# A change to a kernel

A Trainium2 kernel in raw Bass. Each change is traced through the code before it is run; then its result is given, and at the end why.

## The inputs

From the reference program:

~~~python
D_MODEL = 1024
BATCH = 1
SEQ = 1024
DEPTH = 1
CHUNK = 64
POOL_WIDTH = D_MODEL // 2
POOL_WINDOWS = (2, 4, 8, 16)
N_POOL_GROUPS = len(POOL_WINDOWS)
POOL_GROUP = POOL_WIDTH // N_POOL_GROUPS
SB_WIDTH = D_MODEL - POOL_WIDTH
SB_HEAD_DIM = 64
SB_HEADS = SB_WIDTH // SB_HEAD_DIM
Q_BLOCK = 128
D_FF = 4 * D_MODEL
PLE_DIM = 256
IN_WIDTH = POOL_WIDTH + 3 * SB_WIDTH
EPS = 1e-6
MLA_HEADS = 8
MLA_Q_RANK = 384
MLA_KV_RANK = 256
MLA_NOPE = 64
MLA_ROPE = 32
MLA_V = 64
MLA_SCALE = 1.0 / math.sqrt(MLA_NOPE + MLA_ROPE)
ROPE_THETA = 10000.0
FOX_HEADS = 8
FOX_DIM = 64
FOX_SCALE = 1.0 / math.sqrt(FOX_DIM)
D_FF_2 = 2816
CONV_WIDTH = 3
BLOCK_Q = 128
N_ADA = 6
IN_SPLITS = (
    MLA_Q_RANK,
    MLA_KV_RANK,
    MLA_ROPE,
    FOX_HEADS * FOX_DIM,
    FOX_HEADS * FOX_DIM,
    FOX_HEADS * FOX_DIM,
    FOX_HEADS,
    D_MODEL,
    D_MODEL,
)
D_IN = sum(IN_SPLITS)
IN_OFFSETS = tuple(int(v) for v in np.cumsum(IN_SPLITS)[:-1])
_drawn_inputs = setup_inputs
def setup_inputs(seed=0):
    out = dict(first_inputs(seed))
    for name, value in second_inputs(seed + 1).items():
        if name != "x":
            out[name + "_2"] = value
    return out
def setup_inputs(seed=0):
    import zlib
    import numpy as np
    out = dict(_drawn_inputs(seed))
    spreads = {}
    factors = {'g_ple': 3.617,
     'b_ada_2': 8.0,
     'norm_mix_g_2': 8.0,
     'q_norm_g_2': 8.0,
     'w_uq_2': 6.013,
     'kv_norm_g_2': 8.0,
     'b_forget_2': 2.967,
     'norm_ffn_g_2': 3.495,
     'conv_b_2': 23.165}
    for name, (base, spread) in spreads.items():
        noise = np.random.default_rng([zlib.crc32(name.encode()), seed]).standard_normal(out[name].shape)
        drawn = base * np.exp(spread * noise) if base else spread * noise
        out[name] = __import__('jax').numpy.asarray(drawn.astype(out[name].dtype))
    for name, factor in factors.items():
        out[name] = (out[name] * factor).astype(out[name].dtype)
    return out
~~~

## The kernel

This version passes the check below. Parts that the changes do not touch are left out, as marked.

~~~python
from contextlib import ExitStack, contextmanager
import concourse.bass as bass
from concourse import mybir
F32 = mybir.dt.float32
F32R = mybir.dt.float32r
I32 = mybir.dt.int32
ALU = mybir.AluOpType
ACT = mybir.ActivationFunctionType
AX = mybir.AxisListType.X
P = 128
S = 1024
D = 1024
KD = D // P
HALF = 512
# ... lines 15 to 18 left out
HD = 64
# ... lines 20 to 24 left out
W_AT, W_TOTAL = {}, 0
# ... lines 26 to 30 left out
    at = 0
# ... lines 32 to 40 left out
STICK = [(p, c, j) for p in range(4) for c in range(4) for j in range(2 * c + 1, -1, -1)]
STICK_Q = 256
EXP_LN_TABLES = 6
class Flag:
    def __init__(self, sem, base=0):
        self.sem = sem
        self.base = base
    def at(self, n):
        return self.sem, self.base + n
# ... lines 50 to 62 left out
def _program(nc, ctx, wall, wada, x_t, p_t, c_row, cols1, cols2, b_ada, pos, consts, out):
# ... lines 64 to 66 left out
    KB = 1024
    W0 = 16512
    MAIN = W0 + 24 * KB
    TEMP = MAIN + 160 * KB
    SMALL = TEMP + 20 * KB
    def slots(name, first, n, dt=F32, shape=None):
        return nc.alloc_sbuf_tensor_at(name, shape or [P, n, S], dt, offset=MAIN + first * 4 * KB)
    def temp(name, first, n=1, dt=F32, shape=None):
        return nc.alloc_sbuf_tensor_at(name, shape or [P, n, S], dt, offset=TEMP + first * 4 * KB)
# ... lines 76 to 83 left out
    ident = small("ident", P, F32R)
    neg_ones = small("neg_ones", P, F32R)
    neg_tri = small("neg_tri", P, F32R)
    mask = small("mask", P, F32R)
# ... lines 88 to 96 left out
    ps = ctx.enter_context(nc.psum_tensor("ps", [P, 8, HALF], F32))
    def pair(n):
        return ps[:, 2 * n:2 * n + 2, :].rearrange("p b n -> p (b n)")
    def sem(name):
        return ctx.enter_context(nc.semaphore(name))
    w_landed = [sem("w_landed_0"), sem("w_landed_1")]
    w_split = sem("w_split")
    w_used = sem("w_used")
    flags, counted = [], []
    counts = (10, 18)
    def F(name):
        flags.append(Flag(sem(name), START))
        return flags[-1]
# ... lines 110 to 113 left out
    tile_lo = F("tile_lo")
    square_ready = F("square_ready")
    square_added = F("square_added")
    stat_full = F("stat_full")
    mean_ready = F("mean_ready")
    rstd_ready = F("rstd_ready")
    loaded = F("loaded")
    stored = F("stored")
    dve_step = F("dve_step")
    act_step = F("act_step")
    residual_ready = F("residual_ready")
    evac = F("evac")
    z_full, l_done, sp_done, sph_done, spl_done = (F(n) for n in ("z_full", "l_done", "sp_done", "sph_done", "spl_done"))
    sum_done, suml_done, sumh_done = F("sum_done"), F("suml_done"), F("sumh_done")
    c_full, a_done, ah_done, al_done, pv_done = F("c_full"), F("a_done"), F("ah_done"), F("al_done"), F("pv_done")
    o_free, q_split, v_split = F("o_free"), F("q_split"), F("v_split")
    score_full, max_done, exp_done, p_ready = F("score_full"), F("max_done"), F("exp_done"), F("p_ready")
    pos_ready, rope_stored = F("pos_ready"), F("rope_stored")
    acc_zero, emb_ready = F("acc_zero"), F("emb_ready")
    top_done, inverse_done = F("top_done"), F("inverse_done")
    k_in_ready, k_hi, q_hi, v_hi = F("k_in_ready"), F("k_hi"), F("q_hi"), F("v_hi")
    k_split, forget_q = F("k_split"), F("forget_q")
    turn_full, forget_rows = F("turn_full"), [F("forget_rows_0"), F("forget_rows_1")]
    gate_stored = [F("gate_stored_0"), F("gate_stored_1")]
    gates_in = [F("gates_in_0"), F("gates_in_1")]
    ada_landed = [sem("ada_landed_0"), sem("ada_landed_1")]
    x_landed = [sem(f"x_landed_{k}") for k in range(8)]
    cols_landed = sem("cols_landed")
# ... lines 142 to 147 stand in the diff
        load = mybir.InstLoadActFuncSet(name=nc.get_next_instruction_name(), act_func_set_id=EXP_LN_TABLES)
        nc.scalar.add_instruction(load)
    def load_weights(sp, g0, n):
        first, last = g0 + 3, min(g0 + n + 3, W_TOTAL)
        def load(b, slot):
            sp.wait_ge(w_split, 2 * (b - 1))
            sp.dma_start(w_raw[:, slot, :], at_row(wall, b)).then_inc(w_landed[slot], 16)
        pairs = (last - first) // 2
        if pairs > 1:
            with sp.Fori(0, pairs) as i:
                for u in range(2):
                    load(i * 2 + (first + u), (first + u) % 2)
            first += 2 * pairs
        for b in range(first, last):
            load(b, b % 2)
    def split_weights(pool, g0, n):
        first, last = g0 + 1, min(g0 + n + 1, W_TOTAL)
        def split(b, slot, landed):
            pool.wait_ge(w_landed[slot], landed)
            pool.wait_ge(w_used, b + 1)
            nc.gpsimd.tensor_tensor(w_hi[:, slot, :], w_raw[:, slot, :], one.to_broadcast([P, S]),
# ... lines 169 to 172 left out
        pairs = (last - first) // 2
# ... lines 174 to 193 left out
    def use_block(pe, b, slot, nk, per_block, x_hi, x_lo, k0, job, bank_job, ring):
        pe.wait_ge(w_split, b * 2 + 2)
        for m in range(per_block):
            pe.wait_ge(*pair_free.at(job + (m - ring + 1)))
            last = product(pe, slot, m * nk, nk, x_hi, x_lo, k0, 2 * ((bank_job + m) % ring))
            last.then_inc(tile_full.sem if m < per_block - 1 else w_used, 1)
    def first_two(pe, g0, nk, x_hi, x_lo, job, x_flag, x_from=0):
# ... lines 201 to 203 left out
        for k in range(nk):
            pe.wait_ge(*x_flag.at(x_from + k + 1))
            for u in range(2):
# ... lines 207 to 211 left out
                if k == nk - 1:
                    last.then_inc(w_used, 1)
# ... lines 214 to 225 left out
    def wait_tile(eng, b, per_block, m, tiles_before):
        if m == per_block - 1:
            eng.wait_ge(w_used, b + 3)
# ... lines 229 to 248 left out
    def act_squares(act, src, k0, n, added0=0, ready0=0):
# ... lines 250 to 287 left out
    def dve_apply(dve, src, k0, n, gain, lo_out, hi_out, o0, shift=None, done=0):
        def lo(k):
# ... lines 290 to 294 left out
            else:
                nc.vector.scalar_tensor_tensor(
                    out=lo_out[:, o0 + k, :], in0=tmp[:, k % 2, :], scalar=shift(k),
                    in1=hi_out[:, o0 + k, :].bitcast(F32), op0=ALU.add, op1=ALU.subtract
                ).then_inc(tile_lo.sem, 1)
        for k in range(n):
            if k >= 2:
                dve.wait_ge(*tile_lo.at(done + k - 1))
            nc.vector.scalar_tensor_tensor(out=tmp[:, k % 2, :], in0=src[:, k0 + k, :], scalar=gain(k),
                                           in1=rstd[:, 0, :], op0=ALU.mult, op1=ALU.mult
                                           ).then_inc(tile_tmp.sem, 1)
            if k:
                lo(k - 1)
        lo(n - 1)
    def act_apply(act, n, hi_out, o0, shift=None, done=0):
        for k in range(n):
            act.wait_ge(*tile_tmp.at(done + k + 1))
            nc.scalar.activation(hi_out[:, o0 + k, :], tmp[:, k % 2, :], ACT.Identity,
                                 bias=0.0 if shift is None else shift(k)).then_inc(tile_hi.sem, 1)
    res = slots("residual", 16, 8)
# ... lines 315 to 318 left out
    v_tok1 = temp("v_tokens_1", 0, 4, F32, [P, 8, HALF])
    C1, C2 = (lambda name, k: cols[:, COLS1[name] + k:COLS1[name] + k + 1]), \
             (lambda name, k: cols[:, COLS2[name] + k:COLS2[name] + k + 1])
    cst = slots("constants_in", 24, 1, F32, [P, 6, P])
    rstd_col = small("rstd_columns", 8)
# ... lines 324 to 329 stand in the diff
    win = temp("window_sums", 0, 2)
    dif = temp("pool_difference", 3, 2)
    with nc.Block() as block:
        @block.sync
        def _(sp):
            sp.sem_inc(w_used, 2)
            for f in flags:
                sp.sem_inc(f.sem, START)
    G = W_AT["qkvu"]
# ... lines 339 to 344 stand in the diff
                src = wall[TILE_OF[b], :, :]
            elif b == 12:
                src = wall[W_AT["pool"], :, :]
            elif b < 17:
                src = wall[V1:V1 + 4, :, (b - 13) * 256:(b - 12) * 256].rearrange("m p c -> p m c")
                dst = dst.rearrange("p (m c) -> p m c", m=4)
            else:
                src = wall[b, :, :]
            sp.dma_start(dst, src).then_inc(w_landed[b % 2], 16)
        @block.sync
        def _(sp):
            sp.dma_start(cols[:, 0:N_COLS1], cols1).then_inc(cols_landed, 16)
            load_front(sp, 0)
            for k in range(2):
                sp.dma_start(res[:, k, :], x_t[:, k, :]).then_inc(x_landed[k], 16)
            load_front(sp, 1)
            for k in range(2, 8):
                sp.dma_start(res[:, k, :], x_t[:, k, :]).then_inc(x_landed[k], 16)
            sp.dma_start(cst[:, :, :], consts[:, 0:6 * P].rearrange("p (a b) -> p a b", b=P)
                         ).then_inc(loaded.sem, 16)
            sp.dma_start(inv_count[:, :], consts[:, 6 * P:6 * P + 16]).then_inc(loaded.sem, 16)
            sp.dma_start(ada_bias[:, :], b_ada).then_inc(loaded.sem, 16)
# ... lines 367 to 373 stand in the diff
                pool.wait_ge(w_landed[b % 2], 16 * (b // 2 + 1))
                pool.wait_ge(w_used, b + 1)
                nc.gpsimd.tensor_scalar(w_hi[:, b % 2, :], w_raw[:, b % 2, :], 1.0, 1.0, ALU.mult, ALU.mult
                                        ).then_inc(w_split, 1)
                pool.wait_ge(w_split, b * 2 + 1)
                nc.gpsimd.tensor_tensor(w_lo[:, b % 2, :], w_raw[:, b % 2, :],
                                        w_hi[:, b % 2, :].bitcast(F32), ALU.subtract).then_inc(w_split, 1)
        @block.scalar
        def _(act):
            load_exp_ln()
            act.wait_ge(cols_landed, 16)
            for k in range(8):
                act.wait_ge(x_landed[k], 16)
                nc.scalar.activation(x_hi[:, k, :], res[:, k, :], ACT.Identity, scale=C1("g_mix_pre", k)
# ... lines 388 to 390 left out
                nc.scalar.activation(sq[:, k % 2, :], res[:, k, :], ACT.Square).then_inc(square_ready.sem, 1)
# ... lines 392 to 394 left out
            nc.scalar.activation(rstd[:, 0, :], ln_ms[:, 0, :], ACT.Exp, scale=-0.5).then_inc(rstd_ready.sem, 1)
# ... lines 396 to 398 left out
            nc.scalar.activation(rstd_col[:, :], rstd_col[:, :], ACT.Exp, scale=-0.5).then_inc(rstd_ready.sem, 1)
            for b in range(4, 12):
                hi, s = (q1_hi, HD ** -0.5) if b < 8 else (k1_hi, 1.0)
                act.wait_ge(*pair_free.at(b + 1))
                nc.scalar.activation(hi[:, b % 4, :], raw1[:, TILE_OF[b], :], ACT.Identity, scale=s
                                     ).then_inc(qk_hi_done.sem, 1)
                if b < 8:
                    g = b - 4
                    act.wait_ge(*tile_tmp.at(g + 1))
                    nc.scalar.activation(d_hi[:, g, :], dif[:, g % 2, :], ACT.Identity).then_inc(tile_hi.sem, 1)
            for g in range(4):
                if g < 3:
                    act.wait_ge(*tile_full.at(g + 1))
                else:
                    act.wait_ge(w_used, 12 + 3)
                nc.scalar.activation(y_pool[:, g, :], pair((g + 2) % 4), ACT.Identity, scale=C1("pool_scale", g)
                                     ).then_inc(y_pool_done.sem, 1)
            act.wait_ge(*rstd_ready.at(4))
            for t in range(8):
                if t < 7:
                    act.wait_ge(*v_full.at(t + 1))
                else:
                    act.wait_ge(w_used, 16 + 3)
# ... lines 422 to 424 left out
        def _(pe):
# ... lines 426 to 436 left out
            for g in range(4):
# ... lines 438 to 448 left out
                last.then_inc(w_used if g == 3 else tile_full.sem, 1)
            for i in range(4):
                slot = (13 + i) % 2
                pe.wait_ge(w_split, (13 + i) * 2 + 2)
                for t in range(8):
                    if i == 0 and t % 2 == 0:
                        pe.wait_ge(*y_pool_done.at(t // 2 + 1))
# ... lines 456 to 463 left out
                    if t == 7:
                        last.then_inc(w_used, 1)
# ... lines 466 to 468 left out
        def _(dve):
# ... lines 470 to 482 left out
            dve.wait_ge(*loaded.at(48))
# ... lines 484 to 492 left out
            def pool_group(g):
                nonlocal n
                u = raw1[:, U1 + g, :]
                src = u
                dve.wait_ge(*pair_free.at(g + 1))
                for e in range(g + 1):
                    dst = win[:, e % 2, :]
                    w = 1 << e
                    nc.vector.tensor_copy(dst[:, 0:w], src[:, 0:w]).then_inc(dve_step.sem, 1)
# ... lines 502 to 505 left out
                    src = dst
# ... lines 507 to 513 left out
                nc.vector.tensor_tensor(dif[:, g % 2, 0:w], src[:, 0:w], u[:, 0:w], ALU.subtract
# ... lines 515 to 517 left out
                nc.vector.scalar_tensor_tensor(out=dif[:, g % 2, w:S], in0=src[:, w:S], scalar=1.0 / w,
# ... lines 519 to 523 left out
            def low(b):
                hi, lo, s = (q1_hi, q1_lo, HD ** -0.5) if b < 8 else (k1_hi, k1_lo, 1.0)
                dve.wait_ge(*qk_hi_done.at(b - 3))
                nc.vector.scalar_tensor_tensor(out=lo[:, b % 4, :], in0=raw1[:, TILE_OF[b], :], scalar=s,
                                               in1=hi[:, b % 4, :].bitcast(F32), op0=ALU.mult,
                                               op1=ALU.subtract).then_inc(qk_lo_done.sem, 1)
            for b in range(12):
                wait_tile(dve, b, 1, 0, 0)
                nc.vector.tensor_tensor(raw1[:, TILE_OF[b], :], pair(b % 2), rstd[:, 0, :], ALU.mult
                                        ).then_inc(pair_free.sem, 1)
                if b > 4:
                    low(b - 1)
# ... lines 536 to 545 stand in the diff
        act.wait_ge(*o_free.at(n))
        nc.scalar.activation(o_low[:, 0:HALF], ps[HD:P, 6 + c, :], ACT.Copy).then_inc(evac.sem, 1)
    def o_add(dve, n, h, c, o_out, tile):
        dve.wait_ge(*evac.at(n + 1))
        dst = (o_out[h * HD:(h + 1) * HD, bass.ds(tile, 1), c * HALF:(c + 1) * HALF]
# ... lines 551 to 567 stand in the diff
        return STICK[k][2] == 0
    def on_diagonal(k):
        return STICK[k][2] == 2 * STICK[k][1]
    def columns(k):
        return slice(P if first_of_chunk(k) else 0, STICK_Q)
    def chunk_no(k):
        return 4 * STICK[k][0] + STICK[k][1]
    def sums_to(k):
        return sum(not last_of_chunk(n) for n in range(k + 1))
# ... lines 577 to 588 stand in the diff
                act.wait_ge(*z_full.at(k + 1))
                act.wait_ge(*sp_done.at(k - 3))
                nc.scalar.activation(at(e_buf, k), z_bank(k)[:, :, columns(k)], ACT.Exp).then_inc(e_done.sem, 1)
            def log(k):
                act.wait_ge(*e_done.at(k + 1))
                nc.scalar.activation(at(e_buf, k), at(e_buf, k), ACT.Ln, bias=1.0).then_inc(l_done.sem, 1)
# ... lines 595 to 628 stand in the diff
                dve.wait_ge(*l_done.at(k + 1))
                nc.vector.scalar_tensor_tensor(out=at(sp_buf, k), in0=at(e_buf, k), scalar=SOFTPLUS_TOP,
                                               in1=z_bank(k)[:, :, columns(k)], op0=ALU.min, op1=ALU.max
                                               ).then_inc(sp_done.sem, 1)
            def high(k):
                dve.wait_ge(*sp_done.at(k + 1))
                if k >= 4:
                    if last_of_chunk(k - 4):
                        dve.wait_ge(*c_full.at(k - 3))
                    else:
                        dve.wait_ge(*t_done.at(sums_to(k - 4)))
                nc.vector.tensor_copy(at(sph, k), at(sp_buf, k)).then_inc(sph_done.sem, 1)
            def low(k):
                dve.wait_ge(*sph_done.at(k + 1))
                nc.vector.tensor_tensor(at(spl, k), at(sp_buf, k), at(sph, k).bitcast(F32), ALU.subtract
                                        ).then_inc(spl_done.sem, 1)
# ... lines 645 to 695 stand in the diff
                    return
                pe.wait_ge(*t_copied.at(sums_to(k - 1)))
                for n, t in enumerate((sph, spl)):
                    last = nc.tensor.matmul(t_bank()[:, :, columns(k)], neg_ones[:, :], at(t, k),
                                            start=n == 0 and first_of_chunk(k), stop=True, skip_group_check=True)
                last.then_inc(t_done.sem, 1)
            def values(k):
# ... lines 703 to 727 stand in the diff
    G = W_AT["out1"]
    def mix_squares(act, g0, n, sq0):
        for k in range(n):
            wait_tile(act, g0 + k, 1, 0, 0)
            act.wait_ge(*square_added.at(sq0 + k - 1))
            nc.scalar.activation(sq[:, k % 2, :], pair(k % 2), ACT.Square).then_inc(square_ready.sem, 1)
    def mix_evac(dve, n, dst, sq0, added0):
        for k in range(n):
            dve.wait_ge(*square_ready.at(sq0 + k + 1))
            if k:
                dve.wait_ge(*square_added.at(added0 + k))
                nc.vector.tensor_tensor(msq[:, 0, :], msq[:, 0, :], sq[:, k % 2, :], ALU.add
                                        ).then_inc(square_added.sem, 1)
            else:
                nc.vector.tensor_copy(msq[:, 0, :], sq[:, 0, :]).then_inc(square_added.sem, 1)
            nc.vector.tensor_copy(dst[:, k, :], pair(k % 2)).then_inc(pair_free.sem, 1)
# ... lines 744 to 752 stand in the diff
        def _(pool):
            split_weights(pool, G, 8)
        @block.scalar
        def _(act):
            def square(k):
                if k >= 2:
                    act.wait_ge(*stat_full.at(k - 1))
                nc.scalar.activation(sq[:, k % 2, :], o1[:, k, :], ACT.Square).then_inc(square_ready.sem, 1)
            def pool_hi(g):
                nc.scalar.activation(y_hi[:, g, :], y_pool[:, g, :], ACT.Identity).then_inc(tile_hi.sem, 1)
# ... lines 763 to 768 left out
            for k in range(4):
# ... lines 770 to 772 left out
                nc.scalar.activation(hms[:, k % 2, :], hms[:, k % 2, :], ACT.Exp, scale=-0.5
# ... lines 774 to 777 left out
                nc.scalar.activation(y_hi[:, 4 + k, :], o1[:, k, :], ACT.Identity).then_inc(tile_hi.sem, 1)
# ... lines 779 to 781 left out
        def _(pe):
            for k in range(4):
                pe.wait_ge(*square_ready.at(k + 1))
                if k >= 2:
                    pe.wait_ge(*mean_ready.at(k - 1))
                for c in range(2):
                    last = nc.tensor.matmul(ps[:, 4 + 2 * (k % 2) + c, :], head_ones[:, :],
                                            sq[:, k % 2, c * HALF:(c + 1) * HALF], start=True, stop=True)
                last.then_inc(stat_full.sem, 1)
            dense(pe, G, 8, 8, 1, y_hi, y_lo, x_flag=tile_lo)
# ... lines 792 to 827 left out
    G = W_AT["mlp1"]
# ... lines 829 to 841 left out
    with nc.Block() as block:
        @block.sync
        def _(sp):
            sp.wait_ge(*rstd_ready.at(4))
            sp.wait_ge(*tile_tmp.at(8))
            sp.dma_start(c_act[:, 0, :], c_row).then_inc(loaded.sem, 16)
# ... lines 848 to 853 left out
            first = G + 3
# ... lines 855 to 871 left out
        def _(pool):
            split_weights(pool, G, 64)
        @block.scalar
        def _(act):
# ... lines 876 to 892 left out
            act.wait_ge(*loaded.at(16))
# ... lines 894 to 925 left out
        def _(dve):
# ... lines 927 to 945 left out
            def add_down(b, full, at):
                for u in range(2):
                    for m in range(4):
                        wait_tile(dve, b + u, 4, m, full + 3 * u)
                        nc.vector.tensor_tensor(acc[:, 4 * u + m, :], acc[:, 4 * u + m, :], pair((m + at) % 4),
                                                ALU.add).then_inc(pair_free.sem, 1)
# ... lines 952 to 971 left out
            nc.vector.tensor_tensor(ada[:, :], ada[:, :], ada_bias[:, :], ALU.add).then_inc(ada_read.sem, 1)
# ... lines 973 to 984 left out
    with nc.Block() as block:
        @block.sync
        def _(sp):
            sp.dma_start(p_raw[:, :, :], p_t).then_inc(loaded.sem, 16)
            load_weights(sp, GP, 10)
        @block.gpsimd
        def _(pool):
            split_weights(pool, GP, 10)
        @block.scalar
        def _(act):
            act_squares(act, acc, 0, 8)
            act.wait_ge(*loaded.at(16))
            for k in range(2):
                nc.scalar.activation(p_hi[:, k, :], p_raw[:, k, :], ACT.Identity).then_inc(tile_hi.sem, 1)
            act_rstd(act, 1)
            for k in range(8):
                act.wait_ge(*residual_ready.at(k + 1))
                nc.scalar.activation(x_hi[:, k, :], res[:, k, :], ACT.Identity).then_inc(tile_hi.sem, 1)
# ... lines 1003 to 1019 left out
        def _(pe):
            pe_sum_squares(pe, 8)
            pe.wait_ge(*tile_lo.at(2))
            for u in range(2):
                use_block(pe, GP + u, (GP + u) % 2, 2, 4, p_hi, p_lo, 0, 4 * u, 0, 2)
            first_two(pe, GG, 8, x_hi, x_lo, 8, tile_lo, 2)
            pe_stat(pe, 15)
            dense(pe, GG + 2, 6, 8, 1, x_hi, x_lo, job0=10)
        @block.vector
        def _(dve):
# ... lines 1030 to 1035 left out
            def add_square(k, src, flag, done, added):
# ... lines 1037 to 1041 left out
                else:
                    nc.vector.tensor_copy(msq[:, 0, :], src[:, 0, :]).then_inc(square_added.sem, 1)
# ... lines 1044 to 1092 left out
    G = W_AT["in2"]
# ... lines 1094 to 1100 left out
    with nc.Block() as block:
        @block.sync
        def _(sp):
            sp.dma_start(cols[:, 0:N_COLS2], cols2).then_inc(loaded.sem, 16)
            sp.dma_start(residual_dram, res[:, :, :]).then_inc(stored.sem, 16)
            load_weights(sp, G, 34)
        @block.gpsimd
        def _(pool):
            split_weights(pool, G, 34)
# ... lines 1110 to 1134 left out
        def _(pe):
            pe_stat(pe, 0)
            dense(pe, G, 34, 8, 1, x_hi, x_lo, x_flag=tile_lo)
        @block.vector
        def _(dve):
            dve.wait_ge(*loaded.at(16))
# ... lines 1141 to 1200 left out
        return sum(1 for m, _ in GROUPS if m < n)
# ... lines 1202 to 1206 left out
        last = [m for m in range(-STEPS, n) if prob_slot(m % STEPS) == prob_slot(n % STEPS)][-1]
# ... lines 1208 to 1214 left out
    def softmax_attention(block, scale, prob, vs, act_split, dve_split, pe_ready, operands, o_out, o_tile):
# ... lines 1216 to 1242 left out
        def _(act):
# ... lines 1244 to 1250 left out
            def hi(p, n):
# ... lines 1252 to 1258 left out
            def output(p, n):
                for k in due(n, 1):
                    act.wait_ge(*pv_done.at(p * 4 + (k + 1)))
                    o_copy(act, p * 4 + k, k % 2)
# ... lines 1263 to 1268 left out
        def _(pe):
            def scores(p, n):
# ... lines 1271 to 1275 left out
                for c in range((w + HALF - 1) // HALF):
                    ks = slice(c * HALF, min(w, (c + 1) * HALF))
                    dst = ps[:, 2 * (n % 2) + c, 0:ks.stop - ks.start]
# ... lines 1279 to 1295 left out
            def values(p, n):
                for k in due(n, 0):
                    h, c = k // 2, k % 2
                    hi, lo = (pt_hi, pt_lo) if c else (pt0_hi, pt0_lo)
# ... lines 1300 to 1302 left out
                    pe.wait_ge(*o_free.at(p * 4 + (k - 1)))
# ... lines 1304 to 1312 left out
        def _(dve):
# ... lines 1314 to 1326 left out
            def lo(p, n):
                hi, low = turned_out(n)
                for q, (m, g) in enumerate(GROUPS):
                    if m == n:
                        a, b = 4 * g, min(4 * g + 4, block_of(n) + 1)
                        dve.wait_ge(*tile_hi.at(p * NG + (q + 1)))
                        cs = slice((block_of(n) % 4) * P, (block_of(n) % 4 + 1) * P)
# ... lines 1334 to 1336 left out
            def output(p, n):
                for k in due(n, 1):
                    o_add(dve, p * 4 + k, k // 2, k % 2, o_out, o_tile(p))
# ... lines 1340 to 1360 left out
    with nc.Block() as block:
        @block.sync
        def _(sp):
            sp.dma_start(mask_in[:, :], consts[:, 5 * P:6 * P]).then_inc(loaded.sem, 16)
        @block.scalar
        def _(act):
            load_exp_ln()
            act.wait_ge(*dve_step.at(2))
            nc.scalar.activation(f_l[fr, 0, :], f_x[fr, 0, :], ACT.Abs).then_inc(act_step.sem, 1)
            act.wait_ge(*act_step.at(1))
            nc.scalar.activation(f_l[fr, 0, :], f_l[fr, 0, :], ACT.Exp, scale=-1.0).then_inc(act_step.sem, 1)
            act.wait_ge(*act_step.at(2))
            nc.scalar.activation(f_l[fr, 0, :], f_l[fr, 0, :], ACT.Ln, bias=1.0).then_inc(act_step.sem, 1)
        @block.tensor
        def _(pe):
            for m in range(4):
                if m >= 2:
                    pe.wait_ge(*evac.at(m - 1))
                for b in range(8):
                    last = nc.tensor.transpose(ps[:, 2 * (m % 2) + b // 4, (b % 4) * P:(b % 4 + 1) * P],
                                               raw2[:, FV + m, b * P:(b + 1) * P], ident_f)
                last.then_inc(turn_full.sem, 1)
        @block.vector
        def _(dve):
# ... lines 1385 to 1396 left out
            dve.wait_ge(*loaded.at(16))
# ... lines 1398 to 1421 left out
    with nc.Block() as block:
        @block.sync
        def _(sp):
            for p in range(4):
                for h in range(2):
                    row = p * 2 + (HD + h)
                    for dst, flag, heads, rows in ((k_rest[h], forget_rows[h], 2, ((0, 2), (1, 3))),
                                                   (q_rest, forget_q, 1, ((2, 0), (3, 1)))):
                        if 2 * p + h >= heads:
                            sp.wait_ge(*score_full.at(p * STEPS + 8 * (h - heads + 1)))
                        for at, src in rows:
                            sp.dma_start(dst[HD + at:HD + at + 1, :].bitcast(F32),
                                         f_rows[row:row + 1, src, :].bitcast(F32)).then_inc(flag.sem, 16)
        def act_split(act, p, n):
# ... lines 1436 to 1444 left out
            if q is not None:
# ... lines 1446 to 1448 left out
                for dst in (q_both[h * HD:(h + 1) * HD, :], q_rest[0:HD, :]):
                    nc.scalar.activation(dst, at_tile(raw2[h * HD:(h + 1) * HD, :, :], m + FQ), ACT.Copy,
                                         scale=HD ** -0.5).then_inc(q_hi.sem, 1)
            if n == 0:
                act.wait_ge(*pv_done.at(p * 4))
                nc.scalar.activation(vs2[:, :, :, 0:HD], v_pair(v_tok2, p), ACT.Copy).then_inc(v_hi.sem, 1)
# ... lines 1455 to 1499 left out
    with nc.Block() as block:
        @block.sync
        def _(sp):
            sp.dma_start(rope[:, :, :], rope_dram).then_inc(loaded.sem, 16)
            load_weights(sp, GQ, 6)
        @block.gpsimd
        def _(pool):
            split_weights(pool, GQ, 6)
        @block.scalar
        def _(act):
            act_squares(act, raw2, CQ, 3)
            act_rstd(act, 1)
            act_apply(act, 3, cx_hi, 0)
            act.wait_ge(*tile_lo.at(3))
            for k in range(2):
                nc.scalar.activation(sq[:, k, :], raw2[:, CKV + k, :], ACT.Square).then_inc(square_ready.sem, 1)
            act_rstd(act, 2)
            act_apply(act, 2, cx_hi, 3, done=3)
            for h in range(8):
                wait_tile(act, GQ + h // 2, 2, h % 2, h // 2)
                nc.scalar.activation(qm[0:HD, h, :], pair(h % 2)[0:HD, :], ACT.Copy).then_inc(act_step.sem, 1)
        @block.tensor
        def _(pe):
            pe_stat(pe, 3)
            pe_stat(pe, 5)
            dense(pe, GQ, 4, 3, 2, cx_hi, cx_lo, x_flag=tile_lo)
            pe.wait_ge(*tile_lo.at(5))
            for u in range(2):
                use_block(pe, GK + u, (GK + u) % 2, 2, 4, cx_hi, cx_lo, 3, 8 + 4 * u, 0, 2)
            for m in range(4):
                pe.wait_ge(*pair_free.at(16 + m - 1))
                for b in range(8):
                    last = nc.tensor.transpose(ps[:, 2 * (m % 2) + b // 4, (b % 4) * P:(b % 4 + 1) * P],
                                               vt[:, m, b * P:(b + 1) * P], ident_f)
                last.then_inc(turn_full.sem, 1)
        @block.vector
        def _(dve):
# ... lines 1537 to 1545 left out
            dve.wait_ge(*loaded.at(16))
# ... lines 1547 to 1583 left out
        def _(act):
            act.wait_ge(*dve_step.at(3))
            for h in range(2):
                nc.scalar.activation(m_kh[h][HD:HD + ROPE, 0, :], r_k[HD:HD + ROPE, 0, :], ACT.Identity
                                     ).then_inc(act_step.sem, 1)
        @block.vector
        def _(dve):
            rows = slice(HD, HD + ROPE)
            nc.vector.tensor_tensor(r_k[rows, 0, :], raw2[0:ROPE, KRF, :], rope_cos[0:ROPE, 0, :], ALU.mult
                                    ).then_inc(dve_step.sem, 1)
            nc.vector.tensor_tensor(k_in[rows, 0, :], raw2[ROPE:2 * ROPE, KRF, :], rope_sin[ROPE:2 * ROPE, 0, :],
                                    ALU.mult).then_inc(dve_step.sem, 1)
            dve.wait_ge(*dve_step.at(2))
            nc.vector.tensor_tensor(r_k[rows, 0, :], r_k[rows, 0, :], k_in[rows, 0, :], ALU.add
                                    ).then_inc(dve_step.sem, 1)
            for h in range(2):
                dve.wait_ge(*act_step.at(h + 1))
                nc.vector.tensor_tensor(m_kl[h][rows, 0, :], r_k[rows, 0, :], m_kh[h][rows, 0, :].bitcast(F32),
                                        ALU.subtract).then_inc(dve_step.sem, 1)
    act_step.close(2)
    dve_step.close(5)
    with nc.Block() as block:
        def act_split3(act, p, n):
            k, q = heads_due(p, n)
            if k is not None and not (isinstance(p, int) and p == 3 and n == 11):
# ... lines 1609 to 1615 left out
                nc.scalar.activation(m_kh[h][0:HD, 0, :], k_in[0:HD, 0, :], ACT.Copy).then_inc(k_hi.sem, 1)
# ... lines 1617 to 1622 left out
            if n == 0:
                act.wait_ge(*pv_done.at(p * 4))
                nc.scalar.activation(vs3[:, :, :, 0:HD], v_pair(v_tok3, p), ACT.Copy).then_inc(v_hi.sem, 1)
        def dve_split3(dve, p, n):
            k, q = heads_due(p, n)
            if k is not None and not (isinstance(p, int) and p == 3 and n == 11):
                m, h = k
                dve.wait_ge(*k_hi.at(m * 2 + (h + 1)))
                nc.vector.tensor_tensor(m_kl[h][0:HD, 0, :], k_in[0:HD, 0, :],
                                        m_kh[h][0:HD, 0, :].bitcast(F32), ALU.subtract).then_inc(k_split.sem, 1)
# ... lines 1633 to 1658 left out
    G = W_AT["o2"]
# ... lines 1660 to 1664 left out
    with nc.Block() as block:
        @block.sync
        def _(sp):
            sp.wait_ge(*tile_lo.at(4))
            for i in range(2):
                load_gates(sp, i)
            load_weights(sp, G, 8)
        @block.gpsimd
        def _(pool):
            split_weights(pool, G, 8)
        @block.scalar
        def _(act):
            for k in range(4):
                nc.scalar.activation(om_hi[:, k, :], qm[:, 2 * k, :], ACT.Identity).then_inc(tile_hi.sem, 1)
            for k in range(4):
                nc.scalar.activation(of_hi[:, k, :], raw2[:, FQ + k, :], ACT.Identity).then_inc(tile_hi.sem, 1)
            for m in range(8):
                act.wait_ge(*tile_tmp.at(m + 1))
                nc.scalar.activation(y2_hi[:, m, :], y_t[:, m % 2, :], ACT.Identity).then_inc(tile_hi.sem, 1)
                if m in (1, 3):
                    load_gates(act, 2 + m // 2)
        @block.tensor
        def _(pe):
            pe.wait_ge(*tile_lo.at(8))
            for i in range(4):
                for q, (a, b) in enumerate(((om_hi, om_lo), (of_hi, of_lo))):
                    use_block(pe, G + 2 * i + q, (G + q) % 2, 4, 2, a, b, 0, 4 * i + 2 * q, 2 * q, 4)
        @block.vector
        def _(dve):
            for k in range(8):
                dve.wait_ge(*tile_hi.at(k + 1))
                src, hi, lo = ((qm[:, 2 * k, :], om_hi, om_lo) if k < 4 else
# ... lines 1697 to 1720 left out
    G = W_AT["out2"]
    with nc.Block() as block:
        @block.sync
        def _(sp):
            sp.dma_start(res2[:, :, :], residual_dram).then_inc(loaded.sem, 16)
            load_weights(sp, G, 8)
            sp.wait_ge(*loaded.at(16))
        @block.gpsimd
        def _(pool):
            split_weights(pool, G, 8)
        @block.tensor
        def _(pe):
            dense(pe, G, 8, 8, 1, y2_hi, y2_lo)
        @block.scalar
        def _(act):
            for k in range(8):
                act.wait_ge(*pair_free.at(k + 1))
                if k >= 2:
                    act.wait_ge(*square_added.at(k - 1))
                nc.scalar.activation(sq[:, k % 2, :], res2[:, k, :], ACT.Square).then_inc(square_ready.sem, 1)
        @block.vector
        def _(dve):
# ... lines 1743 to 1750 left out
            dve.wait_ge(*loaded.at(16))
# ... lines 1752 to 1765 left out
    G = W_AT["mlp2"]
# ... lines 1767 to 1769 left out
    with nc.Block() as block:
        @block.sync
        def _(sp):
            load_weights(sp, G, 66)
        @block.gpsimd
        def _(pool):
            split_weights(pool, G, 66)
# ... lines 1777 to 1837 left out
        def _(dve):
# ... lines 1839 to 1846 left out
            def hidden(b, buf, tile0, n):
                for t in range(2):
                    for half in range(2):
                        dve.wait_ge(*evac.at(n * 2 + (2 * t + half + 1)))
                        y, z = conv_y[:, half, :], pair(2 * t + half)
                        nc.vector.scalar_tensor_tensor(
                            out=y[:, 1:S], in0=z[:, 0:S - 1],
                            scalar=at_col(tile0 + (t + conv_col("conv1", half, 0))), in1=y[:, 1:S],
                            op0=ALU.mult, op1=ALU.add).then_inc(dve_step.sem, 1)
                        dve.wait_ge(*pair_free_up(n, t, half))
                        nc.vector.scalar_tensor_tensor(
                            out=y[:, 2:S], in0=z[:, 0:S - 2],
                            scalar=at_col(tile0 + (t + conv_col("conv0", half, 0))), in1=y[:, 2:S],
                            op0=ALU.mult, op1=ALU.add).then_inc(pair_free.sem, 1)
# ... lines 1861 to 1883 left out
        def _(act):
            act_square_residual(act, res2, 0, 0)
            act_rstd(act, 1)
        @block.tensor
        def _(pe):
            pe_sum_squares(pe, 8)
        @block.vector
        def _(dve):
            for k in range(8):
                nc.vector.scalar_tensor_tensor(out=res2[:, k, :], in0=acc2[:, k, :], scalar=ada_col(5, k),
                                               in1=res2[:, k, :], op0=ALU.mult, op1=ALU.add
                                               ).then_inc(residual_ready.sem, 1)
            dve_mean(dve, 1, -1.0 / D)
            dve.wait_ge(*rstd_ready.at(2))
            for k in range(8):
                nc.vector.scalar_tensor_tensor(out=final[:, k, :], in0=res2[:, k, :],
                                               scalar=C2("norm_final", k), in1=rstd[:, 0, :],
                                               op0=ALU.mult, op1=ALU.mult).then_inc(tile_tmp.sem, 1)
        @block.sync
        def _(sp):
            for k in range(8):
                sp.wait_ge(*tile_tmp.at(k + 1))
                sp.dma_start(out[:, k, :], final[:, k, :]).then_inc(stored.sem, 16)
            sp.wait_ge(*stored.at(128))
def kernel(**inputs):
# ... lines 1909 to 1980 left out
    x_t = a["x"][0].T.reshape(KD, P, S).transpose(1, 0, 2)
# ... lines 1982 to 1996 left out
~~~

## The check

Each version is built for the chip and then run in the instruction-level simulator with its race detector on. The run must end, and the outputs must be finite and agree with the reference within bounds. A version can fail by a data race, a semaphore race, a deadlock, NaN or inf, wrong values, a read of memory that it has not written, or a refusal by the build. The simulator fills memory that was never written with NaN and refuses most reads of bytes that still belong to an earlier tile. The race detector takes semaphore waits and drains, with what follows from them, as order. Queue order serves between TensorE's matmuls and transposes, except in the row-tile case below; on another engine it does not order a compute instruction's write after an earlier compute instruction's read, whatever the distance. It also counts as data races, when nothing orders them, two engines on one PSUM bank and 32-partition quadrant, reads included; two matmuls from different row tiles of one tiling mode into one bank and quadrant; and two Pool instructions in which different Q7 cores both read or both write the same 16 partitions, the cores being counted from each operand's start partition. A wait on an engine's compute instruction covers its earlier compute instructions. Most reads of SBUF or PSUM bytes last written under another tensor's name are refused, padding included.

## Change 1, to the kernel above

~~~diff
--- before.py
+++ after.py
@@ -142,6 +142,7 @@
     v_full, v_copied = F("v_full"), F("v_copied")
     qk_hi_done, qk_lo_done = F("qk_hi_done"), F("qk_lo_done")
     e_done, t_done, t_copied, t_added = (F(n) for n in ("e_done", "t_done", "t_copied", "t_added"))
+    t_zeroed, q_spread, q_zeroed = F("t_zeroed"), F("q_spread"), F("q_zeroed")
     y_pool_done = F("y_pool_done")
     ada_used, ada_full, ada_read = F("ada_used"), F("ada_full"), F("ada_read")
     def load_exp_ln():
@@ -324,6 +325,8 @@
     y_hi, y_lo = x_hi, x_lo
     q1_hi, q1_lo = slots("stick_q_hi", 16, 4, F32R), slots("stick_q_lo", 24, 4, F32R)
     k1_hi, k1_lo = slots("stick_k_hi", 36, 4, F32R), slots("stick_k_lo", 28, 4, F32R)
+    q_wide = [tuple(slots(f"stick_q_{part}_{n}", first + 2 * i, 2, F32R, [P, 4, 2, STICK_Q])
+                    for i, part in enumerate(("hi", "lo"))) for n, first in enumerate((32, 12))]
     y_pool = slots("pool_out", 20, 4)
     d_hi = slots("pool_d_hi", 20, 4, F32R)
     d_lo = slots("pool_d_lo", 32, 4, F32R)
@@ -339,6 +342,12 @@
     TILE_OF = [U1 + m for m in range(4)] + [Q1 + m for m in range(4)] + [K1 + m for m in range(4)]
     V_BANK = [(t + 4) % 8 for t in range(8)]
     with nc.Block() as block:
+        def spread_q(sp, p):
+            for src, dst in zip((q1_hi, q1_lo), q_wide[p % 2]):
+                for h in range(2):
+                    r = slice(h * HD, (h + 1) * HD)
+                    sp.dma_start(dst[r, :, h, :].bitcast(F32), src[r, p, :].bitcast(F32).rearrange("q (c n) -> q c n", c=4)
+                                 ).then_inc(q_spread.sem, 16)
         def load_front(sp, b):
             dst = w_raw[:, b % 2, :]
             if b < 12:
@@ -367,7 +376,11 @@
             for b in range(2, 20):
                 sp.wait_ge(w_split, 2 * (b - 1))
                 load_front(sp, b)
+                if b == 16:
+                    sp.wait_ge(*q_zeroed.at(2))
+                    spread_q(sp, 0)
             sp.wait_ge(*loaded.at(48))
+            sp.wait_ge(*q_spread.at(64))
         @block.gpsimd
         def _(pool):
             for b in range(18):
@@ -536,10 +549,13 @@
                 if 4 <= b < 8:
                     pool_group(b - 4)
             low(11)
+            dve.wait_ge(w_used, 12 + 3)
+            for t in q_wide[0]:
+                nc.vector.memset(t[:, :, :, :].bitcast(F32), 0.0).then_inc(q_zeroed.sem, 1)
     for f, n in ((square_ready, 8), (square_added, 8), (stat_full, 2), (mean_ready, 2), (rstd_ready, 4),
                  (tile_tmp, 4), (tile_hi, 12), (tile_lo, 12), (pair_free, 12), (loaded, 48),
                  (dve_step, 5 + 2 * (1 + 2 + 3 + 4) + 8), (v_full, 7), (v_copied, 8), (tile_full, 3),
-                 (y_pool_done, 4), (qk_hi_done, 8), (qk_lo_done, 8)):
+                 (y_pool_done, 4), (qk_hi_done, 8), (qk_lo_done, 8), (q_zeroed, 2)):
         f.close(n)
     o_low = temp("stick_o_low", 4, 1, F32, [HD, HALF])
     def o_copy(act, n, c):
@@ -551,17 +567,21 @@
                .rearrange("q o n -> q (o n)"))
         nc.vector.tensor_tensor(dst, ps[0:HD, 6 + c, :], o_low[:, 0:HALF], ALU.add
                                 ).then_inc(o_free.sem, 1)
-    def stick_ring(name, first, dt=F32):
-        return slots(name, first, 2, dt, [P, 4, 2, STICK_Q])
-    e_buf = stick_ring("stick_l", 0)
-    sp_buf = stick_ring("stick_sp", 2)
+    ring_at = [MAIN]
+    def stick_ring(name, n, dt=F32):
+        at = ring_at[0]
+        ring_at[0] += n * 2 * STICK_Q * 4
+        assert ring_at[0] <= MAIN + 12 * 4 * KB
+        return nc.alloc_sbuf_tensor_at(name, [P, n, 2, STICK_Q], dt, offset=at)
+    e_buf = stick_ring("stick_l", 4)
+    sp_buf = stick_ring("stick_sp", 3)
     sph = stick_ring("stick_sp_hi", 4, F32R)
-    spl = stick_ring("stick_sp_lo", 6, F32R)
-    a_buf = stick_ring("stick_a", 8)
-    t_sb = slots("stick_later", 10, 1, F32, [P, 2, 2, STICK_Q])
-    o1 = slots("stick_o", 12, 4)
+    spl = stick_ring("stick_sp_lo", 4, F32R)
+    a_buf = stick_ring("stick_a", 4)
+    t_sb = stick_ring("stick_later", 3)
+    o1 = slots("stick_o", 16, 4)
     NS = len(STICK)
-    Z_RING, T_BANK, O_BANK = 3, 6, 7
+    Z_RING, T_BANK, O_BANK = 5, 5, 6
     def first_of_chunk(k):
         return STICK[k][2] == 2 * STICK[k][1] + 1
     def last_of_chunk(k):
@@ -577,12 +597,34 @@
     def adds_to(k):
         return sum(not first_of_chunk(n) for n in range(k + 1))
     def z_bank(k):
-        return ps[:, 2 * (k % Z_RING):2 * (k % Z_RING) + 2, 0:STICK_Q]
+        return ps[:, k % Z_RING, :].rearrange("p (h n) -> p h n", h=2)
+    def last_of_pair(p):
+        return sum(STICK[k][0] <= p for k in range(NS))
+    def freed(k):
+        if k < 0:
+            return a_done.at(0)
+        return a_done.at(k + 1) if first_of_chunk(k) else t_added.at(adds_to(k))
+    def later_of(k):
+        return t_sb[:, 2 if first_of_chunk(k) else k % 2, :, :]
     def t_bank():
         return ps[:, T_BANK, :].rearrange("p (h n) -> p h n", h=2)
     def at(buf, k, cs=None):
-        return buf[:, k % 4, :, cs or columns(k)]
+        return buf[:, k % buf.shape[1], :, cs or columns(k)]
     with nc.Block() as block:
+        @block.sync
+        def _(sp):
+            for p in range(1, 4):
+                if p == 1:
+                    sp.wait_ge(*q_zeroed.at(2))
+                else:
+                    sp.wait_ge(*z_full.at(last_of_pair(p - 2)))
+                    sp.wait_ge(*q_spread.at(64 * p))
+                spread_q(sp, p)
+            sp.wait_ge(*q_spread.at(256))
+        @block.gpsimd
+        def _(pool):
+            for t in q_wide[1]:
+                nc.gpsimd.memset(t[:, :, :, :].bitcast(F32), 0.0).then_inc(q_zeroed.sem, 1)
         @block.scalar
         def _(act):
             def exp(k):
@@ -595,34 +637,28 @@
             def copy_later(k):
                 if last_of_chunk(k):
                     return
-                n = sums_to(k)
-                act.wait_ge(*t_done.at(n))
-                act.wait_ge(*t_added.at(n - 2))
-                nc.scalar.activation(t_sb[:, n % 2, :, columns(k)], t_bank()[:, :, columns(k)], ACT.Identity
+                act.wait_ge(*t_done.at(sums_to(k)))
+                act.wait_ge(*t_added.at(adds_to(k - 1)))
+                nc.scalar.activation(later_of(k)[:, :, columns(k)], t_bank()[:, :, columns(k)], ACT.Identity
                                      ).then_inc(t_copied.sem, 1)
             def probability(k):
                 if first_of_chunk(k):
                     act.wait_ge(*c_full.at(k + 1))
                     act.wait_ge(*pv_done.at(k - 3))
                     nc.scalar.activation(at(a_buf, k), z_bank(k)[:, :, columns(k)], ACT.Exp).then_inc(a_done.sem, 1)
-                elif on_diagonal(k):
-                    new, old = slice(0, P), slice(P, STICK_Q)
-                    act.wait_ge(*t_added.at(adds_to(k)))
-                    nc.scalar.activation(at(a_buf, k, new), z_bank(k)[:, :, new], ACT.Exp)
-                    nc.scalar.activation(at(a_buf, k, old), at(a_buf, k, old), ACT.Exp).then_inc(a_done.sem, 1)
                 else:
                     act.wait_ge(*t_added.at(adds_to(k)))
                     nc.scalar.activation(at(a_buf, k), at(a_buf, k), ACT.Exp).then_inc(a_done.sem, 1)
             load_exp_ln()
-            for i in range(-3, NS):
+            for i in range(-3, NS + 1):
                 if 0 <= i + 2 < NS:
                     log(i + 2)
-                if i >= 0:
-                    probability(i)
+                if i >= 1:
+                    probability(i - 1)
+                if 0 <= i < NS:
+                    copy_later(i)
                 if i + 3 < NS:
                     exp(i + 3)
-                if 0 <= i + 1 < NS:
-                    copy_later(i + 1)
         @block.vector
         def _(dve):
             def softplus(k):
@@ -645,51 +681,50 @@
             def add_later(k):
                 if first_of_chunk(k):
                     return
-                cs = slice(P, STICK_Q) if on_diagonal(k) else columns(k)
                 dve.wait_ge(*c_full.at(k + 1))
                 dve.wait_ge(*t_copied.at(sums_to(k - 1)))
                 dve.wait_ge(*pv_done.at(k - 3))
-                nc.vector.tensor_tensor(at(a_buf, k, cs), z_bank(k)[:, :, cs], t_sb[:, sums_to(k - 1) % 2, :, cs],
-                                        ALU.add).then_inc(t_added.sem, 1)
+                nc.vector.tensor_tensor(at(a_buf, k), z_bank(k)[:, :, columns(k)], later_of(k - 1), ALU.add
+                                        ).then_inc(t_added.sem, 1)
             def output(k):
                 p, c, _ = STICK[k]
                 dve.wait_ge(*pv_done.at(k + 1))
-                nc.vector.tensor_copy(o1[:, p, c * STICK_Q:(c + 1) * STICK_Q], ps[:, O_BANK, 0:STICK_Q]
+                nc.vector.tensor_copy(o1[:, p, c * STICK_Q:(c + 1) * STICK_Q], ps[:, O_BANK + chunk_no(k) % 2, 0:STICK_Q]
                                       ).then_inc(o_free.sem, 1)
-            for i in range(-2, NS + 1):
+            nc.vector.memset(t_sb[:, 2, :, 0:P], 0.0).then_inc(t_zeroed.sem, 1)
+            dve.wait_ge(*t_zeroed.at(1))
+            for i in range(-2, NS + 3):
+                if 0 <= i < NS:
+                    add_later(i)
                 if 0 <= i + 2 < NS:
                     softplus(i + 2)
-                if i >= 1 and last_of_chunk(i - 1):
-                    output(i - 1)
-                if 0 <= i + 1 < NS:
-                    add_later(i + 1)
-                if 0 <= i + 2 < NS:
                     high(i + 2)
                     low(i + 2)
+                if i >= 3 and last_of_chunk(i - 3):
+                    output(i - 3)
         @block.tensor
         def _(pe):
             def scores(k):
                 p, c, j = STICK[k]
                 ks = slice(j * P, (j + 1) * P)
-                cs = columns(k)
-                qs = slice(c * STICK_Q + cs.start, (c + 1) * STICK_Q)
-                pe.wait_ge(*a_done.at(k - Z_RING + 1))
-                for n, (a, b) in enumerate(((k1_hi, q1_hi), (k1_hi, q1_lo), (k1_lo, q1_hi))):
-                    for h in range(2):
-                        r = slice(h * HD, (h + 1) * HD)
-                        last = nc.tensor.matmul(z_bank(k)[:, h, cs], a[r, p, ks], b[r, p, qs],
-                                                start=n == 0, stop=n == 2, skip_group_check=True)
+                q_hi2, q_lo2 = q_wide[p % 2]
+                if k == 0 or STICK[k - 1][0] < p:
+                    pe.wait_ge(*q_spread.at(64 * (p + 1)))
+                pe.wait_ge(*freed(k - Z_RING))
+                for n, (a, b) in enumerate(((k1_hi, q_hi2), (k1_hi, q_lo2), (k1_lo, q_hi2))):
+                    last = nc.tensor.matmul(z_bank(k)[:, :, columns(k)], a[:, p, ks], b[:, c, :, columns(k)],
+                                            start=n == 0, stop=n == 2, skip_group_check=True)
                     if n == 0 and j >= 2 * c:
-                        for h in range(2):
-                            nc.tensor.matmul(z_bank(k)[:, h, cs.start:cs.start + P], ident[:, :], mask[:, :],
-                                             start=False, stop=False, skip_group_check=True)
+                        cs = columns(k).start
+                        nc.tensor.matmul(z_bank(k)[:, :, cs:cs + P], ident[:, :],
+                                         mask[:, :].unsqueeze(1).to_broadcast([P, 2, P]),
+                                         start=False, stop=False, skip_group_check=True)
                 last.then_inc(z_full.sem, 1)
             def sum_block(k):
                 pe.wait_ge(*spl_done.at(k + 1))
                 for n, t in enumerate((sph, spl)):
-                    for h in range(2):
-                        last = nc.tensor.matmul(z_bank(k)[:, h, columns(k)], neg_tri[:, :], at(t, k)[:, h, :],
-                                                start=False, stop=n == 1, skip_group_check=True)
+                    last = nc.tensor.matmul(z_bank(k)[:, :, columns(k)], neg_tri[:, :], at(t, k),
+                                            start=False, stop=n == 1, skip_group_check=True)
                 last.then_inc(c_full.sem, 1)
             def sum_later(k):
                 if last_of_chunk(k):
@@ -703,25 +738,25 @@
                 p, c, j = STICK[k]
                 pe.wait_ge(*a_done.at(k + 1))
                 if first_of_chunk(k):
-                    pe.wait_ge(*o_free.at(chunk_no(k)))
+                    pe.wait_ge(*o_free.at(chunk_no(k) - 1))
                 for h in range(2):
                     r = slice(h * HD, (h + 1) * HD)
-                    last = nc.tensor.matmul(ps[r, O_BANK, columns(k)],
+                    last = nc.tensor.matmul(ps[r, O_BANK + chunk_no(k) % 2, columns(k)],
                                             v_tok1[:, j, (2 * p + h) * HD:(2 * p + h + 1) * HD],
                                             a_buf[:, k % 4, h, columns(k)], start=first_of_chunk(k),
                                             stop=last_of_chunk(k), skip_group_check=True)
                 last.then_inc(pv_done.sem, 1)
-            for i in range(-3, NS + 1):
-                if 0 <= i - 1:
-                    values(i - 1)
-                if 0 <= i + 3 < NS:
-                    scores(i + 3)
+            for i in range(-3, NS + 2):
                 if 0 <= i + 1 < NS:
                     sum_block(i + 1)
                     sum_later(i + 1)
+                if i + 3 < NS:
+                    scores(i + 3)
+                if 0 <= i - 2:
+                    values(i - 2)
     for f, n in ((z_full, NS), (e_done, NS), (l_done, NS), (sp_done, NS), (sph_done, NS), (spl_done, NS),
                  (c_full, NS), (t_done, sums_to(NS - 1)), (t_copied, sums_to(NS - 1)), (t_added, adds_to(NS - 1)), (a_done, NS), (pv_done, NS),
-                 (o_free, 16)):
+                 (o_free, 16), (t_zeroed, 1), (q_spread, 256), (q_zeroed, 2)):
         f.close(n)
     mix = slots("mix", 24, 8)
     hms = temp("head_mean_square", 2, 2)
@@ -744,9 +779,9 @@
     with nc.Block() as block:
         @block.sync
         def _(sp):
-            sp.dma_start(res[:, 0:4, :], x_t[:, 0:4, :]).then_inc(loaded.sem, 16)
-            sp.wait_ge(*tile_lo.at(4))
-            sp.dma_start(res[:, 4:8, :], x_t[:, 4:8, :]).then_inc(loaded.sem, 16)
+            sp.wait_ge(*tile_lo.at(8))
+            for h in range(2):
+                sp.dma_start(res[:, 4 * h:4 * h + 4, :], x_t[:, 4 * h:4 * h + 4, :]).then_inc(loaded.sem, 16)
             load_weights(sp, G, 8)
             sp.wait_ge(*loaded.at(32))
         @block.gpsimd
~~~

### Trace

1. Hunks in order.
   - Flags `t_zeroed`, `q_spread`, `q_zeroed` are added.
   - `q_wide` adds four F32R tensors [P,4,2,256] of 8 KiB each: pair 0 on slots 32-35, pair 1 on slots 12-15.
   - `spread_q` adds four DMAs per head pair.
   - Front SP: after the load of b=16 it waits for `q_zeroed` and spreads p=0. Front DVE: two memsets after `w_used` 15.
   - Stick rings become `e_buf` 4, `sp_buf` 3, `sph` 4, `spl` 4, `a_buf` 4, `t_sb` 3. `o1` moves from slots 12-15 to 16-19.
   - PSUM: z banks 0-4, T bank 5, O banks 6-7.
   - SP and Pool get programs in the stick block. The ACT, DVE and PE loops are reordered.
   - The mix block's `res` load waits for `tile_lo` 8.

2. Space. The rings hold 22 entries of 2*256*4 = 2 KiB, or 44 KiB. The assert allows 48 KiB, so they end inside slot 10 and below slot 12.

3. Does the memset of `q_wide[0]` (slots 32-35) hit `d_lo` or live x data? `d_lo` has those slots and the pool product, block 12, reads it. DVE waits `w_used, 12 + 3`; the count starts at 2, so 15 means block 12 has finished. That PE work follows DVE's `d_lo` writes, so earlier DVE accesses are behind it too. The placements of x and raw1 are left out, but `d_lo` is already written there while x products still run, so x cannot be there.

4. `spread_q(sp, 0)` reads `q1_hi` (ACT) and `q1_lo` (DVE). SP waits `q_zeroed.at(2)`, DVE's last memset, after `low(11)`; the `low` calls waited on `qk_hi_done`. Both writers are covered. Shapes: destination `dst[r, :, h, :]` is [64,4,256]; the source rearranged is [64,4,256]. Partitions lie in dim 0.

5. Can the SP stall deadlock the front? Blocks 13-16 are already issued when SP waits. `w_used` 15 needs only weights through block 12. The later loads 17-19 serve the next dense part. No cycle.

6. Spread counts. Each p adds 4*16 = 64. The Trainium skill warns that with several DMAs sharing a semaphore, a partial count does not tell which landed. Every wait here is a total of all DMAs issued so far: 64 in the front; p=1 issues after that; p=2 waits 128, p=3 waits 192, the end 256. PE waits `64 * (p + 1)`, and the next p cannot be issued before SP sees that same total.

7. Reuse of `q_wide[0]` at p=2: SP waits `z_full.at(last_of_pair(0))` = 20 (chunks of 2, 4, 6, 8 steps), so scores 0-19 are done. p=3 waits for 40. PE at k=40 needs 192, which depends on z_full 20 and q_spread 128 only. Pool's memset of slots 12-15 comes in the new block. The old mix block's first `res` DMA wrote slots 16-19 without a wait, over `q1_hi` that PE had read, so a block boundary orders engines.

8. `o1[:, p]` lies on `q1_hi[:, p]`. Output of p=1 waits `pv_done`, whose PE instructions follow scores that waited `q_spread` 128; the DMA read of slot 17 is over. Slots 18 and 19 follow likewise.

9. Score arithmetic. `q_wide` holds head h only in rows h*64..+63, zero elsewhere, so K=128 gives each head its own product. Output is 2*256 = 512 fp32, one bank. `start` at n=0 clears one bank and writes both heads in one matmul, so no second start destroys a partial sum. The mask at j=2c+1 lands on 128:256, at j=2c on 0:128. The [P,2,P] broadcast matches.

10. z bank k%5: PE scores, ACT exp after `z_full`, DVE softplus after `l_done`, PE `sum_block` after `spl_done`, then ACT (first of chunk) or DVE after `c_full`. `scores(k+5)` waits `freed(k)`: `a_done` for a first step, `t_added` otherwise, the final reader each time. ACT's former diagonal read of z is gone.

11. `sp_buf` has three entries: does softplus(k) overwrite what `low(k-3)` still reads? DVE queue order does not count. `sp_done.at(k-3)` inside exp covers only softplus(k-4), which is not enough. But exp(k) also waits `z_full(k+1)`; PE issues `sum_block(k-2)` before `scores(k)`, and that waited `spl_done.at(k-1)`, after `low(k-2)`. At k=3: sum_block(1) waited spl_done 2, covering low(0) and low(1). Closed through `pe.wait_ge(*spl_done.at(k + 1))`.

12. `e_buf`, four deep, has `sp_done.at(k-3)`. `sph`/`spl` keep the `c_full`/`t_done` wait on k-4. `a_buf` writers wait `pv_done.at(k-3)`.

13. `t_sb`: first-of-chunk copies go to entry 2, columns 128:256; columns 0:128 are zeroed by DVE and waited through `t_zeroed`. `add_later(1)` reads entry 2, all 256 columns, adding zero to the new half. copy_later(k) writes entry k%2; its earlier reader is at the latest add_later(k-1), reading later_of(k-2), covered by `t_added.at(adds_to(k - 1))`. Entry 2's former reader is further back. T bank writes wait `t_copied.at(sums_to(k-1))`.

14. O banks: chunk m uses 6+m%2 and waits `o_free.at(m-1)`, the outputs of chunks 0 to m-2. DVE reads after the last `pv_done`. PE then writes the other bank.

15. Deadlock in the loop. PE trip i needs low(i+1) (DVE i-1), copy_later(i) (ACT i, ahead of exp(i+3)), freed(i-2) (ACT i-1 or DVE i-2), and probability(i-2) (ACT i-1). ACT trip i needs PE i-1 and DVE i-1 before exp, then scores(i+3) of PE i. DVE trip i needs sum_block(i) (PE i-1), copy_later(i-1) (ACT i-1), log(i+2) (ACT i) and values(i-3) (PE i-1). At i=0 and i=40 the order is acyclic. Ends: values(NS-1) at PE i=NS+1, output at DVE i=NS+2, probability at ACT i=NS.

16. Mix block. The `res` load overwrites `o1` and `y_pool`; `tile_lo` 8 follows all y_lo writes, since `dense` takes eight of them. PE's statistics precede `dense`, so no new cycle appears. SP itself waits `loaded.at(32)`, the total of both DMAs; both could be in flight before too, so there is no new hazard.

17. Closes: `q_zeroed` 2 twice, `q_spread` 256, `t_zeroed` 1; all agree.

18. No fault was found. The riskiest access is softplus over the three-deep `sp_buf`, closed by PE's `spl_done` wait ahead of `scores`; the next is `o1` over `q1_hi`, closed by `q_spread.at(64 * (p + 1))`. The forecast is a pass, with left-out placements as the remaining doubt.

Verdict before the run: it passes the check (chance of passing: 85 in 100).

### Result

The version passed the check. It also gave the right result on a Trainium2 chip.

## Why change 1 passed

A near version failed with a semaphore race:

~~~text
SemaphoreRace: PE (I-3341) waits for semaphore $179 q_spread >= 132, which can be met by SP (I-1457) (incremented it to 84), SP (I-1458) (incremented it to 100), SP (I-1459) (incremented it to 116), SP (I-1460) (incremented it to 132) and also by SP (I-1462) (incremented it to 148), SP (I-1463) (incremented it to 164), SP (I-1464) (incremented it to 180), SP (I-1465) (incremented it to 196): on hardware the wait may pass after either.
~~~

From that version to this one:

~~~diff
--- before.py
+++ after.py
@@ -619,4 +619,5 @@
                 else:
                     sp.wait_ge(*z_full.at(last_of_pair(p - 2)))
+                    sp.wait_ge(*q_spread.at(64 * p))
                 spread_q(sp, p)
             sp.wait_ge(*q_spread.at(256))
~~~

All sixteen query-spreading DMAs, four per head pair, add 16 each to one semaphore, `q_spread`. The break that the message reports is on a partial total. For head pair 1, PE waits `q_spread.at(64 * (p + 1))`, which is 128 above the base. That means "pair 1 landed" only if no later spread can add to the count first.

For p=2, SP waits `z_full.at(last_of_pair(0))`, which is 20. Those scores needed only pair 0's 64, so they say nothing about pair 1's DMAs. The next line, `sp.wait_ge(*q_spread.at(64 * p))`, holds SP until 128 before pair 2 is issued, and until 192 before pair 3. Before pair 1, the front block's `q_spread.at(64)` does the same.

The near version lacks that line. Its message names PE's wait for 132, which is 128 plus a base of 4. It is met by four SP increments to 84, 100, 116 and 132 (pair 1), or by four more to 148 through 196 (pair 2).

The Trainium skill's DMA page gives the rule: with two DMAs in flight on one semaphore, a later one's early engine increments can fill the count before the earlier has landed. PE could then read `q_wide[1]` partly unfilled. That consequence was not run.

The trace in hindsight. The forecast was right. One sentence of step 13 is false: "Entry 2's former reader is further back" does not hold after a two-step chunk, as at k=2, where `add_later(1)`, which is `add_later(k-1)`, reads entry 2; the same `t_added.at(adds_to(k - 1))` wait covers it, so the conclusion stands. Step 6 decided the outcome: it listed the totals 64, 128, 192 and 256 and showed that "the next p cannot be issued before SP sees that same total", which is exactly the line the near version lacks. Step 18 nevertheless named the three-deep `sp_buf` as riskiest; its closure by `spl_done` also holds. Step 3 inferred that x is not in slots 32-35 and left raw1's placement open; that rested on left-out lines. The pass settles that for the simulator's check.

To carry over. When several rounds of DMAs count on one semaphore and a consumer waits for a partial total, check that, before it issues the next round, the issuer waits for that same total or for something that follows the consumer's wait; a wait on the consumer's progress in an older round does not stand in for it.
